# Output projection and routing: rescheduled expert-row turns, last-group norm interleaved per row block, first query splits and input transposes moved

A Trainium2 kernel in raw Bass, reviewed for correctness before it was run.

## The reference

~~~python
import jax
import jax.numpy as jnp
from jax import lax
import numpy as np
D_MODEL = 2048
BATCH = 1
SEQ = 512
DEPTH = 1
SB_HEADS = 16
SB_HEAD_DIM = 64
SB_WIDTH = SB_HEADS * SB_HEAD_DIM
SB_BLOCK = 128
RWKV_HEADS = 16
RWKV_HEAD_DIM = 64
RWKV_WIDTH = RWKV_HEADS * RWKV_HEAD_DIM
DECAY_LORA = 64
ICLR_LORA = 64
GATE_LORA = 160
N_SHIFT_MIX = 6
GN_EPS = 64e-5
IN_COLS = 3 * SB_WIDTH + 4 * RWKV_WIDTH + 2 * D_MODEL
IN_SPLITS = (SB_WIDTH, 2 * SB_WIDTH, 3 * SB_WIDTH,
             3 * SB_WIDTH + RWKV_WIDTH, 3 * SB_WIDTH + 2 * RWKV_WIDTH,
             3 * SB_WIDTH + 3 * RWKV_WIDTH, 3 * SB_WIDTH + 4 * RWKV_WIDTH,
             3 * SB_WIDTH + 4 * RWKV_WIDTH + D_MODEL)
PEER_HEADS = 8
PEER_TOPK = 16
N_KEYS = 128
N_EXPERTS = N_KEYS * N_KEYS
PEER_KEY_DIM = 256
PEER_CHUNK = 128
PLE_DIM = 256
LN_EPS = 1e-5
DEEPNORM_ALPHA = (2 * DEPTH) ** 0.25
DEEPNORM_BETA = (8 * DEPTH) ** -0.25
kernel_name = 'hybrid_stickbreak_rwkv7_peer_block'
def _layer_norm(x, g, b):
    xf = x.astype(jnp.float32)
    mu = jnp.mean(xf, axis=-1, keepdims=True)
    var = jnp.mean(jnp.square(xf - mu), axis=-1, keepdims=True)
    return ((xf - mu) * lax.rsqrt(var + LN_EPS) * g + b).astype(x.dtype)
def _shift_lerp(z, mu):
    prev = jnp.pad(z, ((0, 0), (1, 0), (0, 0)))[:, :-1]
    return z + (prev - z) * mu
def _stick_breaking_attention(q, k, v):
    b, t, h, dh = q.shape
    n_blocks = t // SB_BLOCK
    scale = dh ** -0.5
    q_blocks = q.reshape(b, n_blocks, SB_BLOCK, h, dh).transpose(1, 0, 3, 2, 4)
    k_t = k.transpose(0, 2, 1, 3)
    v_t = v.transpose(0, 2, 1, 3)
    key_pos = jnp.arange(t)
    starts = jnp.arange(n_blocks) * SB_BLOCK
    def block(args):
        q_blk, start = args
        z = jnp.einsum('bhqd,bhkd->bhqk', q_blk, k_t).astype(jnp.float32) * scale
        q_pos = start + jnp.arange(SB_BLOCK)
        causal = key_pos[None, :] < q_pos[:, None]
        log_keep = jnp.where(causal, jax.nn.log_sigmoid(-z), 0.0)
        log_later = lax.cumsum(log_keep, axis=3, reverse=True) - log_keep
        w = jnp.where(causal, jnp.exp(jax.nn.log_sigmoid(z) + log_later), 0.0)
        return jnp.einsum('bhqk,bhkd->bhqd', w.astype(v_t.dtype), v_t)
    out = lax.map(block, (q_blocks, starts))
    return out.transpose(1, 0, 3, 2, 4).reshape(b, t, h * dh)
def _rwkv7_scan(r, log_w, k, v, a_vec, b_vec):
    bsz, _, h, n = r.shape
    def step(state, inp):
        r_t, lw_t, k_t, v_t, a_t, b_t = inp
        sa = jnp.einsum('bhvk,bhk->bhv', state, a_t)
        state = (state * jnp.exp(lw_t)[:, :, None, :]
                 + sa[..., None] * b_t[:, :, None, :]
                 + v_t[..., None] * k_t[:, :, None, :])
        return state, jnp.einsum('bhvk,bhk->bhv', state, r_t)
    xs = tuple(z.astype(jnp.float32).transpose(1, 0, 2, 3) for z in (r, log_w, k, v, a_vec, b_vec))
    _, y = lax.scan(step, jnp.zeros((bsz, h, n, n), jnp.float32), xs)
    return y.transpose(1, 0, 2, 3)
def _rwkv7_time_mix(r_in, k_in, v_in, c_in, mu, w0, w_lora1, w_lora2, a0, a_lora1, a_lora2,
                    g_lora1, g_lora2, k_k, k_a, r_k, lnx_w, lnx_b):
    bsz, t, _ = r_in.shape
    def heads(z):
        return z.reshape(bsz, t, RWKV_HEADS, RWKV_HEAD_DIM)
    r = _shift_lerp(r_in, mu[0])
    k = _shift_lerp(k_in, mu[1])
    v = _shift_lerp(v_in, mu[2])
    xw = _shift_lerp(c_in, mu[3])
    xa = _shift_lerp(c_in, mu[4])
    xg = _shift_lerp(c_in, mu[5])
    w = -jax.nn.softplus(-(w0 + jnp.tanh(xw @ w_lora1) @ w_lora2)) - 0.5
    log_decay = -jnp.exp(w.astype(jnp.float32))
    a = jax.nn.sigmoid(a0 + (xa @ a_lora1) @ a_lora2)
    g = jax.nn.sigmoid(xg @ g_lora1) @ g_lora2
    kk = heads(k * k_k).astype(jnp.float32)
    kk = kk / jnp.maximum(jnp.sqrt(jnp.sum(kk * kk, axis=-1, keepdims=True)), 1e-12)
    k = k * (1.0 + (a - 1.0) * k_a)
    rh, kh, vh, ah = heads(r), heads(k), heads(v), heads(a)
    y = _rwkv7_scan(rh, heads(log_decay), kh, vh, -kk, kk * ah)
    mean = jnp.mean(y, axis=-1, keepdims=True)
    var = jnp.mean(jnp.square(y - mean), axis=-1, keepdims=True)
    y = ((y - mean) * lax.rsqrt(var + GN_EPS)).reshape(bsz, t, RWKV_WIDTH) * lnx_w + lnx_b
    bonus = jnp.sum(rh * kh * r_k, axis=-1, keepdims=True) * vh
    y = y.astype(r_in.dtype) + bonus.reshape(bsz, t, RWKV_WIDTH)
    return y * g
def _peer_ffn(x, w_q, sub_keys, expert_u, expert_v):
    bsz, t, d = x.shape
    q = (x @ w_q).reshape(bsz, t, PEER_HEADS, 2, PEER_KEY_DIM // 2)
    s = jnp.einsum('bthcd,cnd->bthcn', q, sub_keys).astype(jnp.float32)
    top_s, top_i = lax.top_k(s, PEER_TOPK)
    cand_s = top_s[..., 0, :, None] + top_s[..., 1, None, :]
    cand_i = top_i[..., 0, :, None] * N_KEYS + top_i[..., 1, None, :]
    cand_s = cand_s.reshape(bsz, t, PEER_HEADS, PEER_TOPK * PEER_TOPK)
    cand_i = cand_i.reshape(bsz, t, PEER_HEADS, PEER_TOPK * PEER_TOPK)
    best_s, best_pos = lax.top_k(cand_s, PEER_TOPK)
    expert_idx = jnp.take_along_axis(cand_i, best_pos, axis=-1)
    gate = jax.nn.softmax(best_s, axis=-1)
    n_chunks = (bsz * t) // PEER_CHUNK
    n_sel = PEER_HEADS * PEER_TOPK
    xs = x.reshape(n_chunks, PEER_CHUNK, d)
    idx = expert_idx.reshape(n_chunks, PEER_CHUNK, n_sel)
    gs = gate.reshape(n_chunks, PEER_CHUNK, n_sel).astype(x.dtype)
    def chunk(args):
        xc, ic, gc = args
        u = jnp.take(expert_u, ic, axis=0)
        act = jax.nn.gelu(jnp.einsum('cd,cjd->cj', xc, u), approximate=False) * gc
        return jnp.einsum('cj,cjd->cd', act, jnp.take(expert_v, ic, axis=0))
    return lax.map(chunk, (xs, idx, gs)).reshape(bsz, t, d)
def setup_inputs(seed: int = 0) -> dict:
    key = jax.random.key(seed)
    ks = jax.random.split(key, 32)
    f32 = jnp.float32
    L = DEPTH
    def nrm(k, shape, scale):
        return jax.random.normal(k, shape, f32) * scale
    return {
        'x': nrm(ks[0], (BATCH, SEQ, D_MODEL), 1.0),
        'p': nrm(ks[1], (DEPTH, BATCH, SEQ, PLE_DIM), 1.0),
        'w_in': nrm(ks[2], (L, D_MODEL, IN_COLS), D_MODEL ** -0.5),
        'rwkv_mu': jax.random.uniform(ks[3], (L, N_SHIFT_MIX, RWKV_WIDTH), f32),
        'rwkv_w0': jax.random.uniform(ks[4], (L, RWKV_WIDTH), f32, -2.0, 1.0),
        'rwkv_w_lora1': nrm(ks[5], (L, RWKV_WIDTH, DECAY_LORA), RWKV_WIDTH ** -0.5),
        'rwkv_w_lora2': nrm(ks[6], (L, DECAY_LORA, RWKV_WIDTH), 0.1 * DECAY_LORA ** -0.5),
        'rwkv_a0': nrm(ks[7], (L, RWKV_WIDTH), 0.1),
        'rwkv_a_lora1': nrm(ks[8], (L, RWKV_WIDTH, ICLR_LORA), RWKV_WIDTH ** -0.5),
        'rwkv_a_lora2': nrm(ks[9], (L, ICLR_LORA, RWKV_WIDTH), 0.5 * ICLR_LORA ** -0.5),
        'rwkv_g_lora1': nrm(ks[10], (L, RWKV_WIDTH, GATE_LORA), RWKV_WIDTH ** -0.5),
        'rwkv_g_lora2': nrm(ks[11], (L, GATE_LORA, RWKV_WIDTH), GATE_LORA ** -0.5),
        'rwkv_k_k': 0.85 + nrm(ks[12], (L, RWKV_WIDTH), 0.05),
        'rwkv_k_a': 1.0 + nrm(ks[13], (L, RWKV_WIDTH), 0.05),
        'rwkv_r_k': nrm(ks[14], (L, RWKV_HEADS, RWKV_HEAD_DIM), 0.1),
        'rwkv_lnx_w': 1.0 + nrm(ks[15], (L, RWKV_WIDTH), 0.02),
        'rwkv_lnx_b': nrm(ks[16], (L, RWKV_WIDTH), 0.02),
        'w_up_a': nrm(ks[17], (L, SB_WIDTH, D_MODEL), SB_WIDTH ** -0.5),
        'w_up_b': nrm(ks[18], (L, RWKV_WIDTH, D_MODEL), RWKV_WIDTH ** -0.5),
        'w_o': nrm(ks[19], (L, D_MODEL, D_MODEL), DEEPNORM_BETA * D_MODEL ** -0.5),
        'ln1_w': 1.0 + nrm(ks[20], (L, D_MODEL), 0.02),
        'ln1_b': nrm(ks[21], (L, D_MODEL), 0.02),
        'peer_w_q': nrm(ks[22], (L, D_MODEL, PEER_HEADS * PEER_KEY_DIM), D_MODEL ** -0.5),
        'peer_sub_keys': nrm(ks[23], (L, 2, N_KEYS, PEER_KEY_DIM // 2), (PEER_KEY_DIM // 2) ** -0.5),
        'peer_u': nrm(ks[24], (L, N_EXPERTS, D_MODEL), D_MODEL ** -0.5),
        'peer_v': nrm(ks[25], (L, N_EXPERTS, D_MODEL), DEEPNORM_BETA),
        'ple_w_gate': nrm(ks[26], (L, D_MODEL, D_MODEL), D_MODEL ** -0.5),
        'ple_w_proj': nrm(ks[27], (L, PLE_DIM, D_MODEL), DEEPNORM_BETA * PLE_DIM ** -0.5),
        'ln2_w': 1.0 + nrm(ks[28], (L, D_MODEL), 0.02),
        'ln2_b': nrm(ks[29], (L, D_MODEL), 0.02),
    }
def reference(x, p, w_in, rwkv_mu, rwkv_w0, rwkv_w_lora1, rwkv_w_lora2, rwkv_a0, rwkv_a_lora1,
              rwkv_a_lora2, rwkv_g_lora1, rwkv_g_lora2, rwkv_k_k, rwkv_k_a, rwkv_r_k, rwkv_lnx_w,
              rwkv_lnx_b, w_up_a, w_up_b, w_o, ln1_w, ln1_b, peer_w_q, peer_sub_keys, peer_u, peer_v,
              ple_w_gate, ple_w_proj, ln2_w, ln2_b):
    bsz, t, _ = x.shape
    for i in range(DEPTH):
        proj = x @ w_in[i]
        sb_q, sb_k, sb_v, rw_r, rw_k, rw_v, rw_c, gate_a, gate_b = jnp.split(proj, IN_SPLITS, axis=-1)
        y_a = _stick_breaking_attention(
            sb_q.reshape(bsz, t, SB_HEADS, SB_HEAD_DIM),
            sb_k.reshape(bsz, t, SB_HEADS, SB_HEAD_DIM),
            sb_v.reshape(bsz, t, SB_HEADS, SB_HEAD_DIM)) @ w_up_a[i]
        y_b = _rwkv7_time_mix(
            rw_r, rw_k, rw_v, rw_c, rwkv_mu[i], rwkv_w0[i], rwkv_w_lora1[i], rwkv_w_lora2[i],
            rwkv_a0[i], rwkv_a_lora1[i], rwkv_a_lora2[i], rwkv_g_lora1[i], rwkv_g_lora2[i],
            rwkv_k_k[i], rwkv_k_a[i], rwkv_r_k[i], rwkv_lnx_w[i], rwkv_lnx_b[i]) @ w_up_b[i]
        mixed = (jax.nn.sigmoid(gate_a) * y_a + jax.nn.sigmoid(gate_b) * y_b) @ w_o[i]
        x = _layer_norm(DEEPNORM_ALPHA * x + mixed, ln1_w[i], ln1_b[i])
        ffn = _peer_ffn(x, peer_w_q[i], peer_sub_keys[i], peer_u[i], peer_v[i])
        ple = jax.nn.sigmoid(x @ ple_w_gate[i]) * (p[i] @ ple_w_proj[i])
        x = _layer_norm(DEEPNORM_ALPHA * x + ffn + ple, ln2_w[i], ln2_b[i])
    return x
_drawn_inputs = setup_inputs
def setup_inputs(seed=0):
    import zlib
    import numpy as np
    out = dict(_drawn_inputs(seed))
    spreads = {}
    factors = {'rwkv_w_lora1': 4.77,
     'rwkv_w_lora2': 4.732,
     'rwkv_k_k': 4.881,
     'rwkv_lnx_w': 3.706,
     'rwkv_lnx_b': 4.149,
     'ln2_w': 2.735,
     'ln2_b': 2.851}
    for name, (base, spread) in spreads.items():
        noise = np.random.default_rng([zlib.crc32(name.encode()), seed]).standard_normal(out[name].shape)
        drawn = base * np.exp(spread * noise) if base else spread * noise
        out[name] = jnp.asarray(drawn.astype(out[name].dtype))
    for name, factor in factors.items():
        out[name] = (out[name] * factor).astype(out[name].dtype)
    return out
~~~

## The kernel before

This version passed the check below.

Parts that the change does not touch are left out, as marked.

~~~python
import itertools
import math
from contextlib import ExitStack
import concourse.bass as bass
from concourse import mybir
P = 128
T = 512
D = 2048
KT = D // P
NB = T // P
IN_COLS = 11264
F32 = mybir.dt.float32
F32R = mybir.dt.float32r
U32 = mybir.dt.uint32
ALU = mybir.AluOpType
ACT = mybir.ActivationFunctionType
AX = mybir.AxisListType.X
def semaphores(nc, ctx, prefix):
    made = []
    def sem(name):
        made.append(nc.alloc_semaphore(prefix + name))
        return made[-1]
# ... lines 23 to 67 left out
LATE = KT
IN_SCAN = 4
EARLY = IN_COLS // P - 2 * LATE
TURNED = EARLY + 16
MOVED_BESIDE_RWKV = 16
MOVED = 38
# ... lines 74 to 83 left out
def project_in(nc, x, w_in, proj_t, expert_u, turned_d, xt):
    GW = 256
    NQ = EARLY
    Q = 4
# ... lines 88 to 90 left out
    with ExitStack() as ctx:
        sem = semaphores(nc, ctx, "a_")
        def sb(name, shape, dt=F32):
            return ctx.enter_context(nc.sbuf_tensor("a_" + name, shape, dt))
# ... lines 95 to 101 left out
        ps = ctx.enter_context(nc.psum_tensor("a_ps", [P, 8, T], F32))
# ... lines 103 to 226 left out
class Late:
    KQ, Q = 4, KT // 4
# ... lines 229 to 278 left out
L = 64
NC = T // L
HD = 64
W = 1024
MB = W // P
H = W // HD
OFF_R = 3 * W
PARAMS = ["rwkv_w0", "rwkv_a0", "rwkv_k_k", "rwkv_k_a", "rwkv_r_k", "rwkv_lnx_w", "rwkv_lnx_b"]
DECAY = -math.exp(-0.5)
def rwkv_prepare(nc, proj_t, rwkv_mu, vecs, w_lora1, w_lora2, a_lora1, a_lora2, g_lora1, g_lora2,
# ... lines 289 to 291 left out
    with ExitStack() as ctx:
        def sb(name, shape, dt=F32):
            return ctx.enter_context(nc.sbuf_tensor("b_" + name, shape, dt))
# ... lines 295 to 329 left out
        ps = ctx.enter_context(nc.psum_tensor("b_ps", [P, 8, T], F32))
# ... lines 331 to 336 left out
        FIRST = 4
        AFTER = {"lora": 4, "gate": 2, "square": 2, "bonus": 2, "turned": 1}
        PER_HEADS = sum(AFTER.values()) - AFTER["lora"]
# ... lines 340 to 345 left out
        NV = 6 + len(PARAMS)
# ... lines 347 to 663 left out
def rwkv_scan(nc, xg_d, gb_d, vk_d, decay_d, wt_d, y_d, proj_t, w_in, xt):
    R = 4
    with ExitStack() as ctx:
        def sb(name, shape, dt=F32):
            return ctx.enter_context(nc.sbuf_tensor("s_" + name, shape, dt))
# ... lines 669 to 677 left out
        ps = ctx.enter_context(nc.psum_tensor("s_ps", [P, 8, T], F32))
        MH = MB // 2
        X, S = (ps[:, n:n + 2, 0:T // 2].rearrange("p h (m j) -> p h m j", j=HD) for n in (0, 4))
        U = X
        late = Late(sb, sem, w_in, proj_t, xt, [ps[:, 2 + n, :] for n in range(2)], IN_COLS // P - IN_SCAN, IN_SCAN, 3, 4)
        assert late.pieces == 2 * NC
        AHEAD = 3
        Y = ps[:, 6, :].rearrange("p (m j) -> p m j", j=HD)
# ... lines 686 to 828 left out
NPAIR = MB
EXP_LN_SET = 6
def attention_and_inverse(nc, proj_t, at_d, gx_d, wt_d, w_in, xt, expert_u, raw_d):
# ... lines 832 to 834 left out
    TOTAL = sum(width)
    BLOCKS = LATE - IN_SCAN
    PIECES = BLOCKS * Late.Q
    AFTER = {"sums0": 1, "sums1": 1, "scores0": 2, "scores1": 2}
    PER_PAIR = sum(AFTER.values())
    assert PER_PAIR * NPAIR == PIECES
    with ExitStack() as ctx:
        def sb(name, shape, dt=F32):
            return ctx.enter_context(nc.sbuf_tensor("d_" + name, shape, dt))
# ... lines 844 to 854 left out
        ps = ctx.enter_context(nc.psum_tensor("d_ps", [P, 8, T], F32))
        re = [sb(f"re{e}", [P, TOTAL]) for e in range(2)]
        late = Late(sb, sem, w_in, proj_t, xt, [ps[:, 6 + n, :] for n in range(2)], IN_COLS // P - LATE, BLOCKS, 2, 3)
        RR, WR, Q = late.RR, late.WR, late.Q
# ... lines 859 to 874 left out
        BESIDE = PIECES * 5 // 6
# ... lines 876 to 913 left out
        def _(pool):
# ... lines 915 to 921 left out
            def causal(tile, done):
                pool.affine_select(out=tile[:, :, 0:P], in_=tile[:, :, 0:P], compare_op=ALU.is_gt, fill=0.0,
                                   base=0, pattern=[[0, NB], [1, P]], channel_multiplier=-1).then_inc(done, 1)
            def first(p, e):
                if p >= 1:
                    pool.wait_ge(sum_done[e], p)
# ... lines 928 to 946 left out
        def _(pe):
# ... lines 948 to 970 left out
            def values(p, e):
# ... lines 972 to 977 left out
                mm.then_inc(out_done[e], 1)
            def pieces(first, count):
                for i in range(first, first + count):
                    late.multiply(pe, i)
            pe.wait_ge(const, 5)
            scores(0, 0)
            scores(0, 1)
# ... lines 985 to 997 left out
        def _(act):
            def scale(p):
                act.wait_ge(qkv_in[p % 2], 48 * (p // 2 + 1))
                act.activation(qs[p % 2][:, :], qkv[p % 2][:, 0, :], ACT.Copy, scale=HD ** -0.5).then_inc(scaled, 1)
            def first(p, e):
                act.wait_ge(v_turned[e], p + 1)
                act.wait_ge(z_done[e], p + 1)
# ... lines 1005 to 1014 left out
                act.wait_ge(abs_done[e], p + 1)
                act.activation(na[e][:, :], na[e][:, :], ACT.Exp, scale=-1.0).then_inc(exp_done[e], 1)
                act.wait_ge(exp_done[e], p + 1)
                act.activation(na[e][:, :], na[e][:, :], ACT.Ln, bias=1.0).then_inc(ln_done[e], 1)
# ... lines 1019 to 1025 left out
            def third(p, e):
# ... lines 1027 to 1030 left out
                act.copy(oc[p % 2][r, :], ps[r, 3 * e, :]).then_inc(copied[e], 1)
            def upper(first, end):
                for i in range(first, min(end, PIECES)):
                    late.upper(act, i)
# ... lines 1035 to 1056 left out
        def _(dve):
            def pieces(first, end):
                for i in range(first, end):
                    late.lower(dve, i)
# ... lines 1061 to 1064 left out
GN_EPS = 64e-5
LN_EPS = 1e-5
ALPHA = 2 ** 0.25
GATE_A, GATE_B = 7 * MB, 7 * MB + KT
def finish_and_mix(nc, y_d, cols_d, bonus_d, gate_d, proj_t, at_d, yb2, w_up_a, w_up_b, w_o, ctx_mixed, ctx_next):
    GB, GW, G = 2, 256, D // 256
    AHEAD, SLOTS, OPEN_B, BANKS, TURN_AT = 5, 8, 3, 6, 6
# ... lines 1072 to 1075 left out
    MERGED = units.index((1, 0))
    with ExitStack() as ctx_rows:
        y, sq, gate, bonus = (ctx_rows.enter_context(nc.sbuf_tensor("m_" + n, [P, MB, T], F32))
                              for n in ("y", "sq", "gate", "bonus"))
    mixed = [ctx_mixed.enter_context(nc.sbuf_tensor(f"mixed_{p}", [P, KT, T], F32R)) for p in ("hi", "lo")]
    at2 = [ctx_next.enter_context(nc.sbuf_tensor(f"m_at{p}", [P, MB, T], F32R)) for p in range(2)]
    next_w = [[z[:, MB // 2 * u:MB // 2 * (u + 1), :] for u in range(2)] for z in at2]
    raw_ring = [ctx_next.enter_context(nc.sbuf_tensor(f"m_raw{q}", [P, MB * GW], F32)) for q in range(3)]
# ... lines 1084 to 1087 left out
    with ExitStack() as ctx:
        def sb(name, shape, dt=F32):
            return ctx.enter_context(nc.sbuf_tensor("m_" + name, shape, dt))
# ... lines 1091 to 1098 left out
        ps = ctx.enter_context(nc.psum_tensor("m_ps", [P, 8, T], F32))
# ... lines 1100 to 1123 left out
        def _(sp):
            def load_w(gi):
                s, g = groups[gi]
                if gi >= 3:
                    s3, g3 = groups[gi - 3]
                    sp.wait_ge(w_lo[s3], GB * g3 + GB)
                sp.dma_start(raw[gi % 3][:, :, :], wv[s][g]).then_inc(raw_in[gi % 3], 16)
            def load_ga(j):
# ... lines 1132 to 1170 left out
            for q in range(3):
                gi = len(groups) + q
                s3, g3 = groups[gi - 3]
                sp.wait_ge(w_lo[s3], GB * g3 + GB)
                sp.dma_start(next_raw[q], out_weights(w_o)[0, q]).then_inc(raw_in[gi % 3], 16)
            for q in range(3):
# ... lines 1177 to 1179 left out
        def _(pe):
            for v, (s, j) in enumerate(units):
                if v == TURN_AT:
                    pe.wait_ge(const, 2)
                    pe.wait_ge(norm_.sem, norm_.at(NB - 1, "norm"))
                    for m in range(MB):
                        if m >= 2:
# ... lines 1187 to 1190 left out
                        t.then_inc(turned, 1)
                pe.wait_ge(w_lo[s], j + 1)
                if v >= BANKS:
                    wait_gated(pe, v - BANKS)
                for k in range(MB):
                    if j == 0:
                        pe.wait_ge(yb_lo if s else at_lo, k + 1)
                    mm = product(pe, ps[:, v % BANKS, :], [w[p][v % 3][:, k, :] for p in range(2)],
                                 [z[:, k, :] for z in (yb2 if s else at2)], k == 0, k == MB - 1)
                mm.then_inc(made, 1)
        def raw_of(eng, v):
            gi, b = divmod(v, GB)
            eng.wait_ge(raw_in[gi % 3], 16 * (gi // 3 + 1))
            if v >= 3:
                eng.wait_ge(made, v - 2)
            return raw[gi % 3][:, :, b * P:(b + 1) * P]
        def lo_part(eng, v):
# ... lines 1208 to 1216 left out
        A_DONE = units.index((0, KT - 1)) + 1
        def next_part(eng, part, q):
            gi = len(groups) + q
            eng.wait_ge(raw_in[gi % 3], 16 * (gi // 3 + 1))
            eng.wait_ge(made, A_DONE)
            if part == "lo":
                eng.wait_ge(next_hi, q + 1)
# ... lines 1224 to 1226 left out
        def _(act):
# ... lines 1228 to 1235 left out
            def square(n):
                act.wait_ge(centre_.sem, centre_.at(n, "centre"))
                act.activation(sq[:, n, :], y[:, n, :], ACT.Square).then_inc(squared, 1)
            def root(n):
# ... lines 1240 to 1260 left out
            for m in range(MB):
                act.wait_ge(turned, m + 1)
                act.activation(yb[:, m, :], ps[:, BANKS + m % 2, :], ACT.Identity, bias=col[:, 12, m:m + 1],
                               scale=col[:, 11, m:m + 1]).then_inc(scaled, 1)
                if m in (2, 5):
                    open_a(1 + m // 3)
# ... lines 1267 to 1295 left out
        def _(dve):
            def heads(t, n):
                return t[:, n, :].rearrange("p (h j) -> p h j", j=HD)
            def each(t, n):
                return t[:, n, :].unsqueeze(2).broadcast_to([P, H, HD])
            def centre(n):
                c = Turn(dve, centre_, n)
                dve.wait_ge(y_in[n], 16)
# ... lines 1304 to 1306 left out
            def spread(n):
# ... lines 1308 to 1310 left out
                c.mark("var", dve.tensor_scalar(var[:, n, :], var[:, n, :], 1.0 / HD, GN_EPS, ALU.mult, ALU.add))
            def norm(n):
                c = Turn(dve, norm_, n)
                dve.wait_ge(rooted, n + 1)
                c.then("inv", dve.reciprocal(var[:, n, :], var[:, n, :]))
                c.mark("norm", dve.tensor_tensor(heads(y, n), heads(y, n), each(var, n), ALU.mult))
            def gate_a(j):
                dve.wait_ge(made, units.index((0, j)) + 1)
                dve.wait_ge(ga_open, j + 1)
                dve.tensor_tensor(ga[:, j % SLOTS, :], ps[:, units.index((0, j)) % BANKS, :], ga[:, j % SLOTS, :],
                                  ALU.mult).then_inc(ga_gated, 1)
            def combine(v, j):
                dve.wait_ge(made, v + 1)
                dve.wait_ge(gb_open, j + 1)
                one, two = ga[:, j % SLOTS, :], gb[:, j % OPEN_B, :]
# ... lines 1326 to 1389 left out
class Norm:
    def __init__(self, nc, ctx, prefix, sem, early=False):
        self.rings = NB if early else 2
        self.early = early
        self.stats = [ctx.enter_context(nc.sbuf_tensor(f"{prefix}_stats{u}", [P, 4, 6], F32)) for u in range(self.rings)]
        self.mv = [ctx.enter_context(nc.sbuf_tensor(f"{prefix}_mv{u}", [P, 3], F32)) for u in range(self.rings)]
# ... lines 1396 to 1398 left out
        self.root, self.centred = sem("root"), sem("centred")
    def stats_of(self, dve, n, part, x):
        return dve.bn_stats(self.stats[n % self.rings][:, part, :], x[:, 512 * part:512 * (part + 1)])
    def moments(self, dve, n, x):
# ... lines 1403 to 1408 left out
        c.mark("eps", dve.tensor_scalar(mv[:, 1:2], mv[:, 1:2], LN_EPS, None, ALU.add))
    def inverse(self, dve, n):
        mv = self.mv[n % self.rings]
        c = Turn(dve, self.inverted, n)
        dve.wait_ge(self.root, n + 1)
        c.then("inv", dve.reciprocal(mv[:, 1:2], mv[:, 1:2]))
        c.mark("less", dve.scalar_tensor_tensor(mv[:, 2:3], mv[:, 0:1], -1.0, mv[:, 1:2], ALU.mult, ALU.mult))
    def scale(self, dve, n, x, gain, shift):
        c = Turn(dve, self.steps, n)
        dve.wait_ge(self.centred, n + 1)
        c.then("gain", dve.tensor_tensor(x, x, gain, ALU.mult))
        c.mark("shift", dve.tensor_tensor(x, x, shift, ALU.add))
    def vector(self, dve, n, x, gain, shift):
        self.moments(dve, n, x)
        self.inverse(dve, n)
        self.scale(dve, n, x, gain, shift)
    def take_root(self, act, n):
        mv = self.mv[n % self.rings]
        act.wait_ge(self.measured.sem, self.measured.at(n, "eps"))
        act.activation(mv[:, 1:2], mv[:, 1:2], ACT.Sqrt).then_inc(self.root, 1)
    def centre(self, act, n, x):
        mv = self.mv[n % self.rings]
        act.wait_ge(self.inverted.sem, self.inverted.at(n, "less"))
        act.activation(x, x, ACT.Identity, bias=mv[:, 2:3], scale=mv[:, 1:2]).then_inc(self.centred, 1)
    def scalar(self, act, n, x):
        self.take_root(act, n)
# ... lines 1435 to 1441 left out
def out_project(nc, mixed, w, raw, w_o, x, ln_w, ln_b, x1_d, expert_u, turned_d, query_raw, query_in, w_q):
    GW, G = 512, D // 512
    KQ = 4
    PIECES = G * (KT // KQ)
    with ExitStack() as ctx:
        def sb(name, shape, dt=F32):
            return ctx.enter_context(nc.sbuf_tensor("o_" + name, shape, dt))
# ... lines 1449 to 1455 left out
        ps = ctx.enter_context(nc.psum_tensor("o_ps", [P, 8, T], F32))
        const, x_in, ln_in, w_hi, w_lo = sem("const"), sem("x_in"), sem("ln_in"), sem("w_hi"), sem("w_lo")
        raw_in = [sem(f"raw_in{u}") for u in range(3)]
        made, added, turned, stored = sem("made"), sem("added"), sem("turned"), sem("stored")
        x2_hi, x2_lo = sem("x2_hi"), sem("x2_lo")
        u_in, u_turned, u_stored = [sem(f"u_in{r}") for r in range(2)], sem("u_turned"), sem("u_stored")
        block = ctx.enter_context(nc.Block())
        uv = turn_view(expert_u)
        wv = out_weights(w_o)
        @block.gpsimd
        def _(pool):
            Setup(pool, const).identity(ident)
        @block.sync
        def _(sp):
            def load_u(i):
                if i >= 2:
                    sp.wait_ge(u_turned, 4 * (i - 1))
                for a in range(4):
                    sp.dma_start(u_raw[i % 2][32 * a:32 * a + 32, :, :], uv[EARLY + i, a]).then_inc(u_in[i % 2], 16)
            def store_u(i):
                sp.wait_ge(u_turned, 4 * i + 4)
                sp.dma_start(turned_d[EARLY + i], u_turn[:, :, :]).then_inc(u_stored, 16)
            for q in range(3):
                sp.sem_inc(raw_in[q], 16)
            for q in range(PIECES):
                if q >= 3:
                    sp.wait_ge(w_lo, q - 2)
                    sp.dma_start(raw[q % 3], wv[q // KQ, q % KQ]).then_inc(raw_in[q % 3], 16)
                if q == 2:
                    sp.dma_start(res[:, :, :], x.rearrange("o (n p) d -> p (o n) d", p=P)).then_inc(x_in, 16)
                if q == 6:
                    sp.dma_start(gain[:, :], ln_w.partition_broadcast(P)).then_inc(ln_in, 16)
                    sp.dma_start(shift[:, :], ln_b.partition_broadcast(P)).then_inc(ln_in, 16)
                if q >= 3:
                    store_u(q - 3)
                if q >= 1:
                    load_u(q - 1)
            store_u(PIECES - 3)
            load_u(PIECES - 1)
            store_u(PIECES - 2)
            store_u(PIECES - 1)
            sp.dma_start(first_query(query_raw), query_weights(w_q)[0][:, :, 0:P]).then_inc(query_in, 16)
            for n in range(NB):
                sp.wait_ge(norm.steps.sem, norm.steps.at(n, "shift"))
                sp.dma_start(x1_d[n * P:(n + 1) * P, :], res[:, n, :]).then_inc(stored, 16)
            sp.wait_ge(stored, 16 * NB)
            sp.wait_ge(u_stored, 16 * PIECES)
        @block.tensor
        def _(pe):
            for q in range(PIECES):
                g, kq = divmod(q, KQ)
                pe.wait_ge(w_lo, q + 1)
                for n in range(NB):
                    j = NB * g + n
                    if kq == 0 and j >= 8:
                        pe.wait_ge(added, j - 7)
                    for k in range(KQ):
                        d = KQ * kq + k
                        mm = product(pe, ps[:, j % 8, :], [z[:, d, n * P:(n + 1) * P] for z in mixed],
                                     [w[p][q % 2][:, k, :] for p in range(2)], d == 0, d == KT - 1)
                    mm.then_inc(made, 1)
            pe.wait_ge(const, 2)
            pe.wait_ge(added, G * NB)
            for n in range(NB):
                pe.wait_ge(norm.steps.sem, norm.steps.at(n, "shift"))
                for k in range(0, KT, 4):
                    j = (n * KT + k) // 4
                    if j >= 8:
                        pe.wait_ge(x2_lo, j - 7)
                    for i in range(4):
                        t = pe.transpose(ps[:, j % 8, i * P:(i + 1) * P], res[:, n, (k + i) * P:(k + i + 1) * P],
                                         ident[:, :])
                    t.then_inc(turned, 1)
        def part_of(eng, part, q):
            eng.wait_ge(raw_in[q % 3], 16 * (q // 3 + 1))
            if q >= 2:
                eng.wait_ge(made, NB * (q - 1))
            if part == "lo":
                eng.wait_ge(w_hi, q + 1)
# ... lines 1535 to 1539 left out
        def _(act):
# ... lines 1541 to 1543 left out
            def keep(n):
                for k in range(0, KT, 4):
                    act.wait_ge(turned, (n * KT + k) // 4 + 1)
                    split(nc.scalar, nc.vector, "hi", *turned_of(n, k), x2_hi)
            for n in range(NB):
                norm.take_root(act, n)
            norm.centre(act, 0, res[:, 0, :])
            for n in range(NB):
                if n + 1 < NB:
                    norm.centre(act, n + 1, res[:, n + 1, :])
                keep(n)
        @block.vector
        def _(dve):
            dve.sem_inc(w_lo, 2)
            dve.wait_ge(x_in, 16)
            def add(g):
                for n in range(NB):
                    j = NB * g + n
                    c = slice(GW * g, GW * (g + 1))
                    dve.wait_ge(made, NB * ((g + 1) * KQ - 1) + n + 1)
                    dve.scalar_tensor_tensor(res[:, n, c], res[:, n, c], ALPHA, ps[:, j % 8, :],
                                             ALU.mult, ALU.add).then_inc(added, 1)
                if g < G - 1:
                    dve.wait_ge(added, NB * (g + 1))
                    for n in range(NB):
                        norm.stats_of(dve, n, g, res[:, n, :])
            def turn_u(i):
                dve.wait_ge(u_in[i % 2], 64 * (i // 2 + 1))
                if i >= 1:
                    dve.wait_ge(u_stored, 16 * i)
                for c in range(4):
                    turn(dve, u_turn[:, 4 * c:4 * c + 4, :], u_raw[i % 2], c).then_inc(u_turned, 1)
            for q in range(2, PIECES):
                part_of(dve, "lo", q)
                if q % KQ == 1:
                    add(q // KQ - 1)
                turn_u(q - 2)
            turn_u(PIECES - 2)
            turn_u(PIECES - 1)
            add(G - 1)
            dve.wait_ge(added, G * NB)
            dve.wait_ge(ln_in, 32)
            def keep_rest(n):
                for k in range(0, KT, 4):
                    dve.wait_ge(x2_hi, (n * KT + k) // 4 + 1)
                    split(nc.scalar, nc.vector, "lo", *turned_of(n, k), x2_lo)
            for n in range(NB):
                norm.moments(dve, n, res[:, n, :])
            for n in range(NB):
                norm.inverse(dve, n)
            for n in range(NB):
                norm.scale(dve, n, res[:, n, :], gain[:, :], shift[:, :])
                if n >= 1:
                    keep_rest(n - 1)
            keep_rest(NB - 1)
PH = 8
TOPK = 16
NKEY = 128
LEAST = -3.0e38
SEL = PH * TOPK
PD = 256
FOLD = 4
FEW = P // FOLD
FETCH = P + FEW
DENSE = T - FETCH
JOBS = SEL + SEL // FOLD
KEPT = 3
def route(nc, x2, w_q, sub_keys, p_in, w_gate, w_proj, x1_d, found, gates, fetch_idx, fetch_gates, base_d, xs_d,
          expert_u, raw_d, query_raw, query_in):
    GW = 256
    NJ = 2 * PH
    CW, CG, KQ, KP = 512, D // 512, 4, PD // P
    PIECE = KT // KQ + 1
    NR = CG * PIECE
    with ExitStack() as ctx:
        def sb(name, shape, dt=F32):
            return ctx.enter_context(nc.sbuf_tensor("f_" + name, shape, dt))
# ... lines 1621 to 1645 left out
        ps = ctx.enter_context(nc.psum_tensor("f_ps", [P, 8, T], F32))
# ... lines 1647 to 1669 left out
        def part_of(eng, part, j):
# ... lines 1671 to 1674 left out
                eng.wait_ge(raw_in[u], 16 * (j // 4 + 1))
            if j >= 2:
                eng.wait_ge(q_made, j - 1)
            if part == "lo":
                eng.wait_ge(w_hi, j + 1)
            here = first_query(query_raw) if j == 0 else raw[u][:, :, (j % 2) * P:(j % 2 + 1) * P]
            split(nc.scalar, nc.gpsimd, part, here, w[0][j % 2][:, :, :],
                  w[1][j % 2][:, :, :], w_hi if part == "hi" else w_lo)
        def depth(r):
            return KP if r % PIECE == PIECE - 1 else KQ
        def raw_piece(r):
            whole = raw[(r // 2) % 2][:, :, :].rearrange("p k c -> p (k c)").rearrange("p (h k c) -> p h k c", h=2, c=CW)
            return whole[:, r % 2, 0:depth(r), :]
        def w_piece(h, r):
            return w[h][r % 2][:, :, :].rearrange("p k c -> p (k c)").rearrange("p (k c) -> p k c", c=CW)[:, 0:depth(r), :]
        def piece_of(eng, part, r):
            eng.wait_ge(piece_in[r % 4], 16 * (r // 4 + 1))
            if r < 2:
                eng.wait_ge(q_made, NJ - 1 + r)
            else:
                g, kq = divmod(r - 2, PIECE)
# ... lines 1696 to 1704 left out
        @block.gpsimd
        def _(pool):
            c = Setup(pool, const)
            c.identity(ident)
            c.step(pool.iota(iota[:, :], pattern=[[1, TOPK]], base=0, channel_multiplier=0))
            assert c.n == 3
            for j in range(NJ):
                part_of(pool, "lo", j)
            def base(g):
                for n in range(NB):
                    pool.wait_ge(opened, g * NB + n + 1)
                    pool.wait_ge(pj_kept, g * NB + n + 1)
                    pool.tensor_tensor(pj[n][:, :], sg[n][:, :], pj[n][:, :], ALU.mult).then_inc(multiplied, 1)
# ... lines 1718 to 1725 left out
        def _(sp):
            for g in range(NJ // 2):
                if g >= 2:
                    sp.wait_ge(w_lo, 2 * g - 2)
                ahead = P if g == 0 else 0
                sp.dma_start(raw[g % 2][:, :, ahead:], wv[g][:, :, ahead:]).then_inc(raw_in[g % 2], 16)
                if g == 0:
                    sp.dma_start(keys[:, :, :], sub_keys.rearrange("o c n d -> n (o c) d")).then_inc(keys_in, 16)
                    sp.dma_start(pin, p_in.rearrange("o q (n p) d -> p (o q n) d", p=P)).then_inc(p_in_done, 16)
                for h in range(2):
                    move_u(sp, expert_u, raw_d, 2 * MOVED + 2 * g + h, u_moved)
# ... lines 1737 to 1750 left out
            for r in range(NR):
                if r < 4:
                    sp.wait_ge(w_lo, NJ - 2 + 2 * (r // 2))
                else:
                    sp.wait_ge(g_lo, r - 3)
# ... lines 1756 to 1770 left out
            sp.wait_ge(xs_stored, 16 * 32)
            sp.wait_ge(u_moved, 64 * 2 * (NKEY - TURNED - MOVED))
            for n in range(NB):
                sp.wait_ge(base_stored[n], 16 * CG)
        @block.tensor
        def _(pe):
            pe.wait_ge(const, 2)
            pe.wait_ge(keys_in, 16)
            for c in range(2):
                t = pe.transpose(ps[:, 7, c * P:(c + 1) * P], keys[:, c, :], ident[:, :])
            t.then_inc(keys_turned, 1)
            pe.wait_ge(p_in_done, 16)
            for k in range(KP):
                for n in range(NB):
                    t = pe.transpose(ps[:, 4 + k, n * P:(n + 1) * P], pin[:, n, k * P:(k + 1) * P], ident[:, :])
                t.then_inc(p_turned, 1)
            def scores(j):
                pe.wait_ge(q_kept, j + 1)
                if j == 0:
                    pe.wait_ge(keys_kept, 1)
                    pe.wait_ge(pt_lo, KP)
                if j >= 4:
                    pe.wait_ge(s_kept, j - 3)
# ... lines 1794 to 1797 left out
            for j in range(NJ):
                pe.wait_ge(w_lo, j + 1)
                if j >= 4:
                    pe.wait_ge(q_kept, j - 3)
                for k in range(KT):
                    mm = product(pe, ps[:, j % 4, :], [w[p][j % 2][:, k, :] for p in range(2)],
                                 [x2[p][:, k, :] for p in range(2)], k == 0, k == KT - 1)
                mm.then_inc(q_made, 1)
                if j >= 1:
                    scores(j - 1)
            scores(NJ - 1)
            pe.wait_ge(q_kept, NJ)
            for r in range(NR):
                g, kq = divmod(r, PIECE)
                pe.wait_ge(g_lo, r + 1)
                for n in range(NB):
# ... lines 1814 to 1816 left out
                    if kq == PIECE - 1:
                        if g == 0:
                            pe.wait_ge(s_kept, NJ - 3 + n)
                        else:
                            pe.wait_ge(pj_kept, (g - 1) * NB + n + 1)
# ... lines 1822 to 1835 left out
        def _(act):
            part_of(act, "hi", 0)
            part_of(act, "hi", 1)
            act.wait_ge(keys_turned, 1)
            act.copy(keys_t[:, :, :].rearrange("p c n -> p (c n)"), ps[:, 7, 0:2 * P]).then_inc(keys_kept, 1)
            for k in range(KP):
                act.wait_ge(p_turned, k + 1)
                split(nc.scalar, nc.vector, "hi", ps[:, 4 + k, :], pt[0][:, k, :], pt[1][:, k, :], pt_hi)
            for j in range(NJ + 1):
# ... lines 1845 to 1859 left out
            def scale_x1(g):
                for n in range(NB):
                    act.wait_ge(x1c_in[n], 16 * (g + 1))
                    act.activation(x1c[n], x1c[n], ACT.Copy, scale=ALPHA).then_inc(x1_scaled, 1)
            def open_gates(g):
                for n in range(NB):
# ... lines 1866 to 1885 left out
                    keep_projection(g - 1)
                    scale_x1(g - 1)
            scale_x1(CG - 1)
            open_gates(CG - 1)
        @block.vector
        def _(dve):
            dve.wait_ge(const, 3)
            dve.tensor_copy(iota_f[:, :], iota[:, :]).then_inc(hd.sem, 1)
            for k in range(KP):
                dve.wait_ge(pt_hi, k + 1)
                split(nc.scalar, nc.vector, "lo", ps[:, 4 + k, :], pt[0][:, k, :], pt[1][:, k, :], pt_lo)
            def top16(c, which, keys_of, rest_of, out, out_i):
                def each(name, make, wait=True):
# ... lines 1899 to 1972 left out
def gate_matrix(nc, found, gates, gate_d, grid_last, last_stored, xs_d, xs):
    QUAD = 4
    NQ = P // QUAD
    SKIP = (FETCH - P) // QUAD
    UNITS = DENSE // QUAD
    RING = 4
    with ExitStack() as ctx:
        def sb(name, shape, dt=F32):
            return ctx.enter_context(nc.sbuf_tensor("g_" + name, shape, dt))
# ... lines 1982 to 1991 left out
        ps = ctx.enter_context(nc.psum_tensor("g_ps", [P, 8, T], F32))
# ... lines 1993 to 2006 left out
        def _(sp):
# ... lines 2008 to 2010 left out
            for n in range(NB - 2):
                sp.wait_ge(grid_kept, NQ * (n + 1) - SKIP)
                first = FETCH - P if n == 0 else 0
                t = P * (n + 1) - FETCH
                sp.dma_start(gv[:, :, t + first:t + P], grid[n % 2][:, :, first:P]).then_inc(grid_stored[n], 16)
            sp.wait_ge(xs_in, 32)
            for stored in grid_stored:
                sp.wait_ge(stored, 16)
        @block.tensor
        def _(pe):
            pe.wait_ge(const, 2)
            for n in range(NB - 1):
                for i, z in enumerate((found[0], found[1], gates)):
                    t = pe.transpose(ps[:, n, i * P:(i + 1) * P], z[:, n + 1, :], ident[:, :])
                t.then_inc(turned, 1)
            for u in range(UNITS):
# ... lines 2027 to 2031 left out
                for i in range(QUAD):
                    mm = pe.matmul(ps[:, 4 + u % RING, i * P:(i + 1) * P], left[u % RING][:, i, :],
                                   right[u % RING][:, i, :], start=True, stop=True)
                mm.then_inc(made, 1)
        @block.scalar
        def _(act):
            for n in range(NB - 1):
                act.wait_ge(turned, n + 1)
                act.copy(by_choice[n][:, :, :].rearrange("p c t -> p (c t)"), ps[:, n, 0:3 * P])
                act.activation(minus[n][:, :], ps[:, n, 0:P], ACT.Copy, scale=-1.0).then_inc(kept, 1)
            act.wait_ge(named, 1)
            act.wait_ge(kept, NB - 1)
            def ones_of(u):
# ... lines 2045 to 2051 left out
                if u >= RING:
                    act.wait_ge(made, u - RING + 1)
                act.activation(right[u % RING][:, :, :], apart[r % 2][:, :, :], ACT.Relu, bias=1.0, scale=-1.0)\
                   .then_inc(right_made, 1)
            ones_of(2)
            for u in range(UNITS):
                n, v = divmod(u + SKIP, NQ)
                if by_act(u + 3) and u + 3 < UNITS:
                    ones_of(u + 3)
                act.wait_ge(made, u + 1)
                if n >= 2 and v == 0:
                    act.wait_ge(grid_stored[n - 2], 16)
# ... lines 2064 to 2069 left out
        def _(dve):
            dve.wait_ge(const, 3)
            dve.tensor_copy(iota_f[:, :], iota[:, :]).then_inc(named, 1)
            dve.wait_ge(named, 1)
            for u in range(UNITS):
                n, v = divmod(u + SKIP, NQ)
                dve.wait_ge(kept, n + 1)
                if u >= RING:
                    dve.wait_ge(made, u - RING + 1)
                for i in range(QUAD):
                    t = v * QUAD + i
# ... lines 2081 to 2088 left out
def experts(nc, x1_d, xs, gate_d, grid_last, last_stored, fetch_idx, fetch_gates, expert_u, turned_d, raw_d, expert_v,
            yt, yt_last, y_fetch):
    STEPS = NKEY
    GRP, Q = 4, 4
    GROUPS = STEPS // GRP
    CH, ADDED = KT, KT - KEPT
    HB = 2
    YB = 8 - HB - KEPT
    AR, RR, UR, VR, WR = 7, 4, 3, 2, 3
    SLOTS = (1, 2, 3, 5, 6, 7, 9, 10, 11, 13)
    EARLY_STEPS, LATE_USES, SPLIT = 4, 22, DENSE - P
    with ExitStack() as ctx:
        def sb(name, shape, dt=F32, side="left"):
            return ctx.enter_context(nc.sbuf_tensor("h_" + name, shape, dt, side=side))
# ... lines 2103 to 2113 left out
        ps = ctx.enter_context(nc.psum_tensor("h_ps", [P, 8, T], F32))
# ... lines 2115 to 2154 left out
        def _(sp):
            def load_u(h):
                s = h // 2
                if h >= UR:
# ... lines 2159 to 2282 left out
        def _(dve):
            def turn_u(s, q):
                if not is_raw(s):
                    return
# ... lines 2287 to 2313 left out
            def add(y):
# ... lines 2315 to 2320 left out
                if y < CH:
                    dve.tensor_copy(out, made).then_inc(y_added, 1)
                else:
                    dve.tensor_tensor(out, out, made, ALU.add).then_inc(y_added, 1)
            def use_row(r):
                of_u, j = use(r)
# ... lines 2327 to 2387 left out
def finish(nc, yt, yt_last, y_first, y_few, base_d, ln_w, ln_b, out_d):
    with ExitStack() as ctx:
        def sb(name, shape, dt=F32):
            return ctx.enter_context(nc.sbuf_tensor("r_" + name, shape, dt))
# ... lines 2392 to 2397 left out
        ps = ctx.enter_context(nc.psum_tensor("r_ps", [P, 8, T], F32))
# ... lines 2399 to 2410 left out
        def _(sp):
            for n in range(NB):
                sp.dma_start(base[n][:, :], base_d[n * P:(n + 1) * P, :]).then_inc(base_in[n], 16)
                if n == 1:
                    sp.dma_start(gain[:, :], ln_w.partition_broadcast(P)).then_inc(ln_in, 16)
                    sp.dma_start(shift[:, :], ln_b.partition_broadcast(P)).then_inc(ln_in, 16)
            for n in range(NB):
                sp.wait_ge(norm.steps.sem, norm.steps.at(n, "shift"))
                sp.dma_start(out_d[0, n * P:(n + 1) * P, :], base[n][:, :]).then_inc(stored, 16)
            sp.wait_ge(stored, 16 * NB)
        @block.tensor
        def _(pe):
            pe.wait_ge(const, 3 + FOLD)
            for n in range(1, NB):
                for g in range(4):
# ... lines 2426 to 2447 left out
        def _(dve):
# ... lines 2449 to 2462 left out
            for n in range(NB):
                if n + 1 < NB:
                    measure(n + 1)
                if n == 0:
                    dve.wait_ge(ln_in, 32)
                norm.scale(dve, n, base[n][:, :], gain[:, :], shift[:, :])
                if n + 1 < NB:
                    norm.inverse(dve, n + 1)
def build(nc, a, out):
    def dram(name, shape):
        return nc.dram_tensor(name, shape, F32, kind="Internal").ap()
# ... lines 2474 to 2486 left out
    xt = [ctx_x.enter_context(nc.sbuf_tensor(f"xt_{p}", [P, KT, T], F32R)) for p in ("hi", "lo")]
# ... lines 2488 to 2494 left out
    with ExitStack() as ctx:
        widths = (("first", SEL), ("few", SEL // FOLD))
        fetch_idx = [ctx.enter_context(nc.sbuf_tensor(f"idx_{n}", [P, c], U32)) for n, c in widths]
        fetch_gates = [ctx.enter_context(nc.sbuf_tensor(f"gates_{n}", [P, c], F32)) for n, c in widths]
        with ExitStack() as ctx_choice:
            found = [ctx_choice.enter_context(nc.sbuf_tensor(f"found{i}", [P, NB, SEL], F32)) for i in range(2)]
            gates = ctx_choice.enter_context(nc.sbuf_tensor("gates", [P, NB, SEL], F32))
            with ExitStack() as ctx_mixed:
                ctx_next = ExitStack()
                with ExitStack() as ctx_yb:
                    yb2 = [ctx_yb.enter_context(nc.sbuf_tensor(f"yb_{p}", [P, MB, T], F32R, side="right"))
# ... lines 2506 to 2508 left out
                query_raw = ctx_mixed.enter_context(nc.sbuf_tensor("query_raw", [P, 4, D // 4], F32, side="right"))
# ... lines 2510 to 2517 left out
            xs = [ctx.enter_context(nc.sbuf_tensor(f"xs{p}", [P, KT, DENSE], F32R, side="right")) for p in range(2)]
            with nc.sbuf_tensor("grid_last", [P, NKEY, P], F32, side="right") as grid_last:
                gate_matrix(nc, found, gates, sums_d, grid_last, last_stored, xs_d, xs)
        yt = ctx.enter_context(nc.sbuf_tensor("yt", [P, KT - KEPT, DENSE], F32))
        yt_last = [ctx.enter_context(nc.sbuf_tensor(f"yt_last{i}", [P, DENSE], F32)) for i in range(KEPT)]
        y_fetch = [ctx.enter_context(nc.sbuf_tensor(f"y_{n}", [P, D], F32, side="right")) for n, _ in widths]
# ... lines 2524 to 2526 left out
INPUTS = ["x", "p", "w_in", "rwkv_mu", "rwkv_w0", "rwkv_w_lora1", "rwkv_w_lora2", "rwkv_a0", "rwkv_a_lora1",
# ... lines 2528 to 2530 left out
def kernel(**inputs):
# ... lines 2532 to 2536 left out
    for name in INPUTS:
        arrays[f"in_{name}"] = np.ascontiguousarray(inputs[name])
        a[name] = nc.dram_tensor(f"in_{name}", arrays[f"in_{name}"].shape, F32, kind="ExternalInput").ap()
    out = nc.dram_tensor("out", (1, T, D), F32, kind="ExternalOutput").ap()
# ... lines 2541 to 2543 left out
~~~

## The change

The change shortens the tail of `out_project` and the head of `route`. All sixteen expert-row turns now fall inside the weight-piece loop, with two turns at pieces 4 and 7. The last column group is added, measured and inverted one row block at a time, while ScalarE takes roots and centres the previous block. In `route`, VectorE makes the first two low query parts while GpSimd does its setup, and the key and `p` transposes move behind the first query product.

~~~diff
--- before.py
+++ after.py
@@ -1461,8 +1461,14 @@
         u_in, u_turned, u_stored = [sem(f"u_in{r}") for r in range(2)], sem("u_turned"), sem("u_stored")
         block = ctx.enter_context(nc.Block())
         uv = turn_view(expert_u)
         wv = out_weights(w_o)
+        FIRST_TURN, DOUBLE = 2, (4, 7)
+        def turns_at(q):
+            if q < FIRST_TURN:
+                return range(0)
+            first = q - FIRST_TURN + sum(d < q for d in DOUBLE)
+            return range(first, first + (2 if q in DOUBLE else 1))
         @block.gpsimd
         def _(pool):
             Setup(pool, const).identity(ident)
         @block.sync
@@ -1485,15 +1491,15 @@
                     sp.dma_start(res[:, :, :], x.rearrange("o (n p) d -> p (o n) d", p=P)).then_inc(x_in, 16)
                 if q == 6:
                     sp.dma_start(gain[:, :], ln_w.partition_broadcast(P)).then_inc(ln_in, 16)
                     sp.dma_start(shift[:, :], ln_b.partition_broadcast(P)).then_inc(ln_in, 16)
-                if q >= 3:
-                    store_u(q - 3)
-                if q >= 1:
-                    load_u(q - 1)
-            store_u(PIECES - 3)
-            load_u(PIECES - 1)
-            store_u(PIECES - 2)
+                if q == 0:
+                    load_u(0)
+                    load_u(1)
+                for i in turns_at(q - 1):
+                    store_u(i)
+                    if i + 2 < PIECES:
+                        load_u(i + 2)
             store_u(PIECES - 1)
             sp.dma_start(first_query(query_raw), query_weights(w_q)[0][:, :, 0:P]).then_inc(query_in, 16)
             for n in range(NB):
                 sp.wait_ge(norm.steps.sem, norm.steps.at(n, "shift"))
@@ -1514,10 +1520,12 @@
                         mm = product(pe, ps[:, j % 8, :], [z[:, d, n * P:(n + 1) * P] for z in mixed],
                                      [w[p][q % 2][:, k, :] for p in range(2)], d == 0, d == KT - 1)
                     mm.then_inc(made, 1)
             pe.wait_ge(const, 2)
-            pe.wait_ge(added, G * NB)
+            pe.wait_ge(added, (G - 1) * NB)
             for n in range(NB):
+                if n == 1:
+                    pe.wait_ge(added, G * NB)
                 pe.wait_ge(norm.steps.sem, norm.steps.at(n, "shift"))
                 for k in range(0, KT, 4):
                     j = (n * KT + k) // 4
                     if j >= 8:
@@ -1546,28 +1554,29 @@
                     act.wait_ge(turned, (n * KT + k) // 4 + 1)
                     split(nc.scalar, nc.vector, "hi", *turned_of(n, k), x2_hi)
             for n in range(NB):
                 norm.take_root(act, n)
-            norm.centre(act, 0, res[:, 0, :])
+                if n >= 1:
+                    norm.centre(act, n - 1, res[:, n - 1, :])
+            norm.centre(act, NB - 1, res[:, NB - 1, :])
             for n in range(NB):
-                if n + 1 < NB:
-                    norm.centre(act, n + 1, res[:, n + 1, :])
                 keep(n)
         @block.vector
         def _(dve):
             dve.sem_inc(w_lo, 2)
             dve.wait_ge(x_in, 16)
+            def add_block(g, n):
+                j = NB * g + n
+                c = slice(GW * g, GW * (g + 1))
+                dve.wait_ge(made, NB * ((g + 1) * KQ - 1) + n + 1)
+                dve.scalar_tensor_tensor(res[:, n, c], res[:, n, c], ALPHA, ps[:, j % 8, :],
+                                         ALU.mult, ALU.add).then_inc(added, 1)
             def add(g):
                 for n in range(NB):
-                    j = NB * g + n
-                    c = slice(GW * g, GW * (g + 1))
-                    dve.wait_ge(made, NB * ((g + 1) * KQ - 1) + n + 1)
-                    dve.scalar_tensor_tensor(res[:, n, c], res[:, n, c], ALPHA, ps[:, j % 8, :],
-                                             ALU.mult, ALU.add).then_inc(added, 1)
-                if g < G - 1:
-                    dve.wait_ge(added, NB * (g + 1))
-                    for n in range(NB):
-                        norm.stats_of(dve, n, g, res[:, n, :])
+                    add_block(g, n)
+                dve.wait_ge(added, NB * (g + 1))
+                for n in range(NB):
+                    norm.stats_of(dve, n, g, res[:, n, :])
             def turn_u(i):
                 dve.wait_ge(u_in[i % 2], 64 * (i // 2 + 1))
                 if i >= 1:
                     dve.wait_ge(u_stored, 16 * i)
@@ -1576,26 +1585,29 @@
             for q in range(2, PIECES):
                 part_of(dve, "lo", q)
                 if q % KQ == 1:
                     add(q // KQ - 1)
-                turn_u(q - 2)
-            turn_u(PIECES - 2)
-            turn_u(PIECES - 1)
-            add(G - 1)
-            dve.wait_ge(added, G * NB)
-            dve.wait_ge(ln_in, 32)
+                for i in turns_at(q):
+                    turn_u(i)
             def keep_rest(n):
                 for k in range(0, KT, 4):
                     dve.wait_ge(x2_hi, (n * KT + k) // 4 + 1)
                     split(nc.scalar, nc.vector, "lo", *turned_of(n, k), x2_lo)
+            def scale(n):
+                if n == 0:
+                    dve.wait_ge(ln_in, 32)
+                norm.scale(dve, n, res[:, n, :], gain[:, :], shift[:, :])
             for n in range(NB):
+                add_block(G - 1, n)
+                dve.wait_ge(added, (G - 1) * NB + n + 1)
                 norm.moments(dve, n, res[:, n, :])
-            for n in range(NB):
-                norm.inverse(dve, n)
-            for n in range(NB):
-                norm.scale(dve, n, res[:, n, :], gain[:, :], shift[:, :])
                 if n >= 1:
-                    keep_rest(n - 1)
+                    norm.inverse(dve, n - 1)
+            norm.inverse(dve, NB - 1)
+            scale(0)
+            for n in range(1, NB):
+                scale(n)
+                keep_rest(n - 1)
             keep_rest(NB - 1)
 PH = 8
 TOPK = 16
 NKEY = 128
@@ -1677,9 +1689,9 @@
                 eng.wait_ge(q_made, j - 1)
             if part == "lo":
                 eng.wait_ge(w_hi, j + 1)
             here = first_query(query_raw) if j == 0 else raw[u][:, :, (j % 2) * P:(j % 2 + 1) * P]
-            split(nc.scalar, nc.gpsimd, part, here, w[0][j % 2][:, :, :],
+            split(nc.scalar, nc.vector if j < 2 else nc.gpsimd, part, here, w[0][j % 2][:, :, :],
                   w[1][j % 2][:, :, :], w_hi if part == "hi" else w_lo)
         def depth(r):
             return KP if r % PIECE == PIECE - 1 else KQ
         def raw_piece(r):
@@ -1707,9 +1719,10 @@
             c = Setup(pool, const)
             c.identity(ident)
             c.step(pool.iota(iota[:, :], pattern=[[1, TOPK]], base=0, channel_multiplier=0))
             assert c.n == 3
-            for j in range(NJ):
+            pool.wait_ge(w_lo, 2)
+            for j in range(2, NJ):
                 part_of(pool, "lo", j)
             def base(g):
                 for n in range(NB):
                     pool.wait_ge(opened, g * NB + n + 1)
@@ -1773,18 +1786,19 @@
             for n in range(NB):
                 sp.wait_ge(base_stored[n], 16 * CG)
         @block.tensor
         def _(pe):
-            pe.wait_ge(const, 2)
-            pe.wait_ge(keys_in, 16)
-            for c in range(2):
-                t = pe.transpose(ps[:, 7, c * P:(c + 1) * P], keys[:, c, :], ident[:, :])
-            t.then_inc(keys_turned, 1)
-            pe.wait_ge(p_in_done, 16)
-            for k in range(KP):
-                for n in range(NB):
-                    t = pe.transpose(ps[:, 4 + k, n * P:(n + 1) * P], pin[:, n, k * P:(k + 1) * P], ident[:, :])
-                t.then_inc(p_turned, 1)
+            def turn_inputs():
+                pe.wait_ge(const, 2)
+                pe.wait_ge(keys_in, 16)
+                for c in range(2):
+                    t = pe.transpose(ps[:, 7, c * P:(c + 1) * P], keys[:, c, :], ident[:, :])
+                t.then_inc(keys_turned, 1)
+                pe.wait_ge(p_in_done, 16)
+                for k in range(KP):
+                    for n in range(NB):
+                        t = pe.transpose(ps[:, 4 + k, n * P:(n + 1) * P], pin[:, n, k * P:(k + 1) * P], ident[:, :])
+                    t.then_inc(p_turned, 1)
             def scores(j):
                 pe.wait_ge(q_kept, j + 1)
                 if j == 0:
                     pe.wait_ge(keys_kept, 1)
@@ -1802,9 +1816,11 @@
                 for k in range(KT):
                     mm = product(pe, ps[:, j % 4, :], [w[p][j % 2][:, k, :] for p in range(2)],
                                  [x2[p][:, k, :] for p in range(2)], k == 0, k == KT - 1)
                 mm.then_inc(q_made, 1)
-                if j >= 1:
+                if j == 0:
+                    turn_inputs()
+                else:
                     scores(j - 1)
             scores(NJ - 1)
             pe.wait_ge(q_kept, NJ)
             for r in range(NR):
@@ -1888,8 +1904,10 @@
             scale_x1(CG - 1)
             open_gates(CG - 1)
         @block.vector
         def _(dve):
+            for j in range(2):
+                part_of(dve, "lo", j)
             dve.wait_ge(const, 3)
             dve.tensor_copy(iota_f[:, :], iota[:, :]).then_inc(hd.sem, 1)
             for k in range(KP):
                 dve.wait_ge(pt_hi, k + 1)
~~~

## The check

The check is the build for the chip, then a run in the instruction-level simulator with its race detector on. The run must end, and the outputs must be finite and agree with the reference within bounds. The ways it can end:

A. it passes
B. a data race: two accesses to the same memory (SBUF, PSUM or DRAM) that nothing orders, a PSUM bank conflict among them
C. a semaphore race: a wait that different increments can meet, or an increment or clear that is not ordered with a wait and can change what the wait sees
D. deadlock or hang: instructions wait on each other for ever, whether the build finds the cycle, the simulator stops, or the run times out
E. NaN or inf turns up in an output or on the way
F. wrong values: finite, but they differ from the reference by more than the check allows
G. a read of memory that was never written or still holds another tile's data, or an access out of bounds
H. the build refuses the kernel: no space, an operand or instruction that the hardware rules do not allow, or a check of the builder such as low-precision accumulation
I. the chip stops the program with an error

## The review, before the run

**Turn schedule.** `turns_at` gives 0 at q=2, 1 at 3, 2–3 at 4, 4 at 5, 5 at 6, 6–7 at 7, 8 at 8, and so on up to 15 at q=15. Every turn 0..15 occurs once.
- SP runs `turns_at(q - 1)`, so the loop stores 0..14, and `store_u(PIECES - 1)` stores 15. Loads are 0 and 1 up front, then i+2 up to 15. The final `u_stored` wait of 256 matches.
- `u_raw`: `load_u(i+2)` waits `u_turned` ≥ 4(i+1), so turn i has finished reading that half. Each `u_in` semaphore has one load outstanding.
- `u_turn`: turn i waits `u_stored` ≥ 16·i, so at most one store is in flight.

**Deadlock at the doubled steps.** At q=4, `turn_u(3)` needs load 3 (issued at SP step 4, after store 1) and store 2 (SP step 5).
- SP step 5 first waits `w_lo` ≥ 3, which VectorE reached at its step 2.
- It then waits `u_turned` ≥ 12, which turn 2 has just given.
- At q=7, `turn_u(7)` needs store 6 at SP step 8, behind `w_lo` ≥ 6. VectorE is already past that.
- The raw load for piece q is issued before SP blocks on the turns of step q−1, so no cycle closes.
- The x load at q=2 has no wait before it, so `dve.wait_ge(x_in, 16)` is met.

**Last group and norm.** `add_block(3, n)` waits `made` ≥ 61+n and reads bank 4+n while TensorE works in a later bank. `dve.wait_ge(added, (G - 1) * NB + n + 1)` orders the new columns before their statistics. Parts 0..2 were measured in `add(0..2)`, and the early form keeps NB rings.
- ScalarE runs root 0, root 1, centre 0, root 2, centre 1, root 3, centre 2, centre 3.
- VectorE runs moments 0, moments 1, inverse 0, moments 2, inverse 1, moments 3, inverse 2, inverse 3.
- Each ScalarE wait is met by an earlier VectorE step, and no VectorE step before `scale(0)` waits for a centre.
- Centre n touches only `res[:, n, :]`, after `inverted` for n. VectorE is then working on other blocks.

**Loosened TensorE wait.** `added` ≥ 12 releases groups 0..2. Transposes for n=0 use j=0..3, banks 0..3, last held by group 2. Group 3 lives in banks 4..7, guarded by the wait at `n == 1`. The `shift` wait for block 0 already comes after all adds, so the lower count cannot expose anything. From j=8, `x2_lo` guards reuse.
- ScalarE's later `keep` calls are safe: `keep_rest(0)` needs `keep(0)`, which needs centre 3, which needs inverse 3. VectorE has issued inverse 3 before `scale(0)`.

**Route, `w_lo`.** This is the place that deserves the least trust, because two engines now increment one semaphore. VectorE gives counts 1 and 2. GpSimd waits `pool.wait_ge(w_lo, 2)` before giving 3..16. No GpSimd increment can therefore meet a wait for 1 or 2, and the total is still 16.
- SP reuses `raw[0]` at g=2 after `w_lo` ≥ 2. By then VectorE has read it and, through its `w_hi` wait, so has ScalarE.
- GpSimd writes `w[1][0]` for j=2 after `q_made` ≥ 1, so product 0 has read VectorE's copy.
- VectorE goes through the same `part_of` waits. The same `split` form with `nc.vector` is already used on SBUF weights.

**Moved transposes.** Product 0 needs only `w_lo` ≥ 1 and bank 0. It depends on ScalarE's first high part, which comes before ScalarE's `keys_turned` wait.
- VectorE's two parts need only loads and `w_hi`, so `pt_lo` still follows. `scores(0)` comes after product 1 and keeps its waits on `keys_kept` and `pt_lo`.
- `q_made` ≥ 1 no longer implies that the transposes are done. ScalarE users of it already sit behind `p_turned` in program order, and GpSimd's j=2 needs `w_hi` ≥ 3 from there.
- `pin` may be a view of other storage. No early writer gains a new freedom over it in the visible code.

Shapes, dtypes and arithmetic are unchanged, and no new storage is allocated.

Chances: A 90, B 3, C 2, D 2, E 0.5, F 1, G 0.5, H 1, I 0.
Forecast: A

## The result

The version passed the check. It also gave the right result on a Trainium2 chip.

## An earlier try

An earlier version of this change failed with a semaphore race:

~~~text
SemaphoreRace: Pool (I-11376) increments semaphore 106:f_w_lo from 2 to 3 and is not ordered after SP (I-11604)'s wait for it >= 2, which can be met by DVE (I-14030) (incremented it to 2) and also by this update: on hardware the wait may pass after either.
~~~

From that version to this one:

~~~diff
--- before.py
+++ after.py
@@ -1714,18 +1714,19 @@
             if part == "lo":
                 eng.wait_ge(g_hi, r + 1)
             split(nc.scalar, nc.gpsimd, part, raw_piece(r), w_piece(0, r), w_piece(1, r), g_hi if part == "hi" else g_lo)
         @block.gpsimd
         def _(pool):
             c = Setup(pool, const)
             c.identity(ident)
             c.step(pool.iota(iota[:, :], pattern=[[1, TOPK]], base=0, channel_multiplier=0))
             assert c.n == 3
+            pool.wait_ge(w_lo, 2)
             for j in range(2, NJ):
                 part_of(pool, "lo", j)
             def base(g):
                 for n in range(NB):
                     pool.wait_ge(opened, g * NB + n + 1)
                     pool.wait_ge(pj_kept, g * NB + n + 1)
                     pool.tensor_tensor(pj[n][:, :], sg[n][:, :], pj[n][:, :], ALU.mult).then_inc(multiplied, 1)
                     pool.wait_ge(multiplied, g * NB + n + 1)
                     pool.wait_ge(x1_scaled, g * NB + n + 1)
~~~

## Which parts matter

Each of these was run through the same check:

- the change without its part at lines 1518 to 1553 (from `pe.wait_ge(added, G * NB)`) of the kernel before: passed the check

## Why

**One semaphore, two producers.** The earlier try settles this place. In `route`, VectorE now makes low parts 0 and 1 and GpSimd makes 2 to 15, and every part increments `w_lo`.

Without `pool.wait_ge(w_lo, 2)`, GpSimd's part 2 waits for its raw data, for `q_made` ≥ 1 and for `w_hi` ≥ 3. `q_made` ≥ 1 comes from product 0, and TensorE began that product on `w_lo` ≥ 1. Nothing in that chain includes VectorE's part 1. GpSimd's increment could therefore be the one that brings the count to 2.

SP's wait for 2 is the one at g = 2, `sp.wait_ge(w_lo, 2 * g - 2)`. It lets a load overwrite `raw[0]`, which part 1 reads. TensorE's `pe.wait_ge(w_lo, j + 1)` at j = 1 has the same weakness. In the failing run the Pool update did go "from 2 to 3", so the counts arrived in the intended order. The detector refused because no instruction forced that order.

The added wait does not make GpSimd wait for SP. It makes VectorE's second increment precede every GpSimd increment, so a passed wait for 2 always means that part 1 is done. From 3 on there is a single producer in program order. That one line was the whole difference from the earlier try, and the version with it passes.

**VectorE's parts come first in its block.** TensorE starts product 0 on `w_lo` ≥ 1 and runs `turn_inputs()` only after it. If VectorE ran its two parts after `dve.wait_ge(pt_hi, k + 1)`, it would wait for transposes that stand behind product 0, while product 0 waited for VectorE. That would be a deadlock (not run). The code has `part_of(dve, "lo", j)` at the top, needing only loads and ScalarE's first two high parts.

**Doubled turns.** `turns_at` yields 0 to 15 once each. VectorE runs `turns_at(q)`, SP stores `turns_at(q - 1)`, and `store_u(PIECES - 1)` adds the last. At VectorE's q = 4, turn 3 needs store 2, which SP issues at its step 5. Before that SP waits `w_lo` ≥ 3, already given by VectorE's part 2, and `u_turned` ≥ 12, given by turn 2. A dropped or repeated index would leave `u_stored` short or give `u_turned` the wrong meaning (not run).

**Last column group.** `dve.wait_ge(added, (G - 1) * NB + n + 1)` orders block n's sum before its statistics. Roots and inverses alternate between ScalarE and VectorE, each needing only an earlier step of the other. All inverses precede `scale(0)`, so ScalarE can finish every centre before its first `keep`. Had inverse 3 been placed after `keep_rest(0)`, VectorE would wait for `keep(0)`, which stands behind centre 3, which waits for inverse 3 (not run).

**TensorE's lower `added` count.** The change without its part at lines 1518 to 1553 passes too. That part holds both the lower count and ScalarE's new root and centre order, so the remaining edits do not depend on either. With the lower count, block 0's transposes use banks 0 to 3, which group 2 has released. They also stand behind block 0's `shift`. VectorE waited for `added` ≥ 16 before it started that scale, so the lower count opens nothing early.

**Not settled.** No run removes the doubled turns or the moved transposes alone. Their safety rests on the code and on the full version's pass. Nothing shown measures whether the change is faster.

## On a chip

Here the chip run also gave the right result, but one right run does not bound engine and DMA timing; the earlier try's counts, too, arrived in the intended order in the simulator while nothing enforced it. On the DMA side, the Trainium skill's page "DMA: Bandwidth & Descriptors" says that an intermediate semaphore value does not tell which bytes have landed. The code meets this by waiting for the full 64 per load on `u_in`, with only one load in flight per semaphore.

## The review in hindsight

The forecast was right. The deciding step was the one marked as deserving the least trust: "GpSimd waits `pool.wait_ge(w_lo, 2)` before giving 3..16. No GpSimd increment can therefore meet a wait for 1 or 2". The earlier try failed on exactly the missing line, so the step closed the real risk.

One thing could have been carried further. The review did not show that the line was needed, by noting that GpSimd's other waits imply only VectorE's part 0, through product 0, and not part 1. That count would have shown that the wait is not redundant.

The remark that the lower `added` count "cannot expose anything" is consistent with the full version's pass. The run that left that part out kept the old count, so it does not test the remark.

## What to carry to other kernels

When work that increments one semaphore is split between two engines, ask for each waited value which increments could be the one that reaches it. If the second engine's first increment does not depend on the first engine's last, a wait can pass for the wrong reason even though the totals match and the run shows the right order. Making the second engine wait for the first engine's final count before its own first increment cured it here.
